# A change to a kernel

A Trainium2 kernel in Tile. Each change is traced through the code before it is run; then its result is given, and at the end why.

## The inputs

From the reference program:

~~~python
D_MODEL = 1024
BATCH = 1
SEQ = 512
DEPTH = 2
EPS = 1e-6
ROPE_THETA = 10000.0
D_FF = 2816
CONV_K = 4
BLOCK = 128
D_MIX = 2 * D_MODEL
SSD_WIDTH = D_MIX // 2
SSD_HEAD_DIM = 64
SSD_HEADS = SSD_WIDTH // SSD_HEAD_DIM
SSD_GROUPS = 2
SSD_STATE = 128
SSD_CONV_DIM = SSD_WIDTH + 2 * SSD_GROUPS * SSD_STATE
SSD_CHUNK = 128
ML_WIDTH = D_MIX - SSD_WIDTH
ML_HEADS = 4
ML_V_DIM = ML_WIDTH // ML_HEADS
ML_QK_DIM = ML_V_DIM // 2
ML_CHUNK = 128
HY_SPLITS = (SSD_WIDTH, SSD_CONV_DIM, SSD_HEADS, ML_HEADS * ML_QK_DIM, ML_HEADS * ML_QK_DIM,
             ML_WIDTH, ML_WIDTH, ML_HEADS, ML_HEADS)
HY_IN = sum(HY_SPLITS)
ATT_HEAD_DIM = 64
ATT_HEADS = D_MODEL // ATT_HEAD_DIM
IDX_HEADS = ATT_HEADS // 2
IDX_DIM = ATT_HEAD_DIM
TOPK_MAX = 256
SA_SPLITS = (ATT_HEADS * ATT_HEAD_DIM, ATT_HEAD_DIM, ATT_HEAD_DIM, IDX_HEADS * IDX_DIM, IDX_DIM, IDX_HEADS)
SA_IN = sum(SA_SPLITS)
N_EVEN = (DEPTH + 1) // 2
N_ODD = DEPTH // 2
~~~

The reference program's inputs, by name, type and shape:

~~~text
x: float32 [1, 512, 1024]
positions: int32 [1, 512]
ffn_norm: float32 [2, 2, 1024]
ffn_w_gate: float32 [2, 2, 1024, 2816]
ffn_w_up: float32 [2, 2, 1024, 2816]
ffn_w_down: float32 [2, 2, 2816, 1024]
mix_norm: float32 [2, 1024]
hy_w_in: float32 [1, 1024, 5656]
hy_conv_w: float32 [1, 4, 1536]
hy_conv_b: float32 [1, 1536]
hy_dt_bias: float32 [1, 16]
hy_a_log: float32 [1, 16]
hy_d_skip: float32 [1, 16]
hy_ssd_norm: float32 [1, 1024]
hy_igate_bias: float32 [1, 4]
hy_fgate_bias: float32 [1, 4]
hy_mlstm_norm: float32 [1, 1024]
hy_w_out: float32 [1, 2048, 1024]
sa_w_in: float32 [1, 1024, 1736]
sa_q_norm: float32 [1, 64]
sa_k_norm: float32 [1, 64]
sa_w_out: float32 [1, 1024, 1024]
~~~

## The kernel

This version passes the check below. Parts that the changes do not touch are left out, as marked.

~~~python
import math
from contextlib import ExitStack
from itertools import chain
import concourse.bass as bass
import concourse.tile as tile
from concourse import mybir
from concourse.masks import make_identity
F32 = mybir.dt.float32
F32R = mybir.dt.float32r
AF = mybir.ActivationFunctionType
ALU = mybir.AluOpType
AX = mybir.AxisListType
P = 128
T = 512
NB = T // P
D = 1024
KC = D // P
FF = 2816
EPS = 1e-6
ROPE_THETA = 10000.0
TOPK = 128
IDX_SCALE = 8 ** -0.5 * 64 ** -0.5
NOTCAUSAL, TAKEN = -3.0e38, -3.4e38
PI32 = 3.1415927410125732
ROUND = 1.5 * 2.0 ** 23
def _pieces(x, n, bits=11):
    out = []
    for _ in range(n):
        m, e = math.frexp(x)
        p = math.ldexp(round(math.ldexp(m, bits)), e - bits)
        out.append(p)
        x -= p
    return out
PERIODS = [(p, _pieces(p, 4)) for p in (2 * math.pi * 512, 2 * math.pi)]
NBIG, BIG = 15, 2056
def bigpad(s):
    n = 1
    for x in s[1:]:
        n *= x
    return (BIG // n, *s[1:])
def weave(main, filler, ratio):
    due = 0.0
    for _ in main:
        due += ratio
        while due >= 1.0:
            next(filler, None)
            due -= 1.0
    drain(filler)
def drain(steps):
    for _ in steps:
        pass
class Feat:
    def __init__(self, tiles):
        self.tiles = tiles
    def __getitem__(self, k):
        return self.tiles[k // 4][:, k % 4]
class Trunk:
    def __init__(self, tc, a, out):
        self.tc, self.nc, self.a, self.out = tc, tc.nc, a, out
    def slot(self, name, dt=F32, shape=(4, T)):
        return self.big.tile([P, *shape], dt, name=name, tag="big", padded_shape=[P, *bigpad(shape)])
    def feat(self, name, n, dt=F32):
        return Feat([self.slot(f"{name}{i}", dt) for i in range(n // 4)])
    def aux(self, name, shape):
        return self.ps_aux.tile([P, *shape], F32, name=name, tag="aux")
    def mmps(self, name, shape=(T,)):
        return self.ps_mm.tile([P, *shape], F32, name=name, tag="mm")
    def split(self, hi, lo, src, eng="act"):
        nc = self.nc
        if eng == "act":
            nc.scalar.activation(hi, src, AF.Copy)
        else:
            nc.vector.tensor_copy(hi, src)
        nc.vector.tensor_tensor(lo, src, hi.bitcast(F32), op=ALU.subtract)
    def whalf(self, raw, n, w):
        hi = self.whl.tile([P, n, w], F32R, name="whi", tag="whi", padded_shape=[P, 1024 // w, w] if 1024 % w == 0 else [P, n, 256])
        lo = self.whl.tile([P, n, w], F32R, name="wlo", tag="wlo", padded_shape=[P, 1024 // w, w] if 1024 % w == 0 else [P, n, 256])
        self.split(hi, lo, raw)
        return hi, lo
    def wraw_tile(self):
        return self.wraw.tile([P, KC, 256], F32, name="wraw", tag="wraw")
    def wload(self, src, lazy=False):
        n = src.shape[0] // P
        raw = self.wraw_tile()[:, 0:n, 0 : src.shape[1]]
        self.nc.sync.dma_start(raw, src.rearrange("(k p) n -> p k n", p=P))
        half = lambda h: self.whalf(raw[:, :, h * P : (h + 1) * P], n, P)
        return half if lazy else [half(h) for h in range(2)]
    def wcols(self, w, c0):
        return self.wload(w[:, c0 : c0 + 256])
    def mm3(self, out, l, r, start, stop):
        mm = self.nc.tensor.matmul
        mm(out, l[0], r[0], start=start, stop=False)
        mm(out, l[0], r[1], start=False, stop=False)
        mm(out, l[1], r[0], start=False, stop=stop)
    def gemm_feat(self, ps, w):
        for k in range(KC):
            self.mm3(ps, (w[0][:, k], w[1][:, k]), (self.xg[0][k], self.xg[1][k]), k == 0, k == KC - 1)
    def setup(self):
        nc, a = self.nc, self.a
        c = self.const
        self.ident = c.tile([P, P], F32, name="ident")
        make_identity(nc, self.ident)
        self.mhalf = c.tile([P, NB], F32, name="mhalf")
        nc.vector.memset(self.mhalf, -0.5)
        self.ones = c.tile([P, P], F32, name="ones")
        nc.vector.memset(self.ones, 1.0)
        self.ones1 = self.ones[:, 0:1]
        self.par = c.tile([P, P], F32, name="par")
        self.params(0, 48, ((0, 32, "ffn_norm", "l i (c p) -> (l i c) p"), (32, 48, "mix_norm", "l (c p) -> (l c) p")))
    def params(self, lo, hi, parts):
        nc = self.nc
        rows = self.tmp.tile([P, P], F32, name="prow", tag="t1")
        for r0, r1, name, form in parts:
            nc.scalar.dma_start(rows[r0 - lo : r1 - lo], self.a[name].rearrange(form, p=P))
        pt = self.aux("ptpar", (P,))
        nc.tensor.transpose(pt[:, 0 : hi - lo], rows[0 : hi - lo], self.ident[0 : hi - lo, 0 : hi - lo])
        nc.vector.tensor_copy(self.par[:, lo:hi], pt[:, 0 : hi - lo])
    def setup_hybrid(self):
        nc, a = self.nc, self.a
# ... lines 120 to 124 left out
        self.triu = c.tile([P, P], F32, name="triu")
        nc.gpsimd.affine_select(
            out=self.triu, in_=self.ones, pattern=[[1, P]], base=0, channel_multiplier=-1, compare_op=ALU.is_ge, fill=0.0
        )
        self.last = c.tile([P, P], F32, name="last")
        nc.gpsimd.affine_select(
            out=self.last, in_=self.ones, pattern=[[0, P]], base=-(P - 1), channel_multiplier=1, compare_op=ALU.is_ge,
            fill=0.0,
        )
    def gain(self, which, k):
        return self.par[:, which * KC + k : which * KC + k + 1]
    def convp(self, k, c):
        return self.par[:, 48 + k * 12 + c : 49 + k * 12 + c]
    def load_x(self, which, ahead=()):
        nc = self.nc
        xin = [self.slot(f"xin{i}", F32, (2, NB, 256)) for i in range(2)]
        first = []
        for i in range(4):
# ... lines 143 to 145 left out
            )
            if i < len(ahead):
                first.append(self.wload(ahead[i], lazy=True))
        for k in range(KC):
            pt = self.mmps("pxt")
            for b in range(NB):
                nc.tensor.transpose(
                    pt[:, b * P : (b + 1) * P],
                    xin[k // 4][:, (k // 2) % 2, b, (k % 2) * P : (k % 2 + 1) * P],
                    self.ident,
                )
            nc.vector.tensor_copy(self.xT[:, k], pt)
            if k % 2 and which is not None:
                self.prep(which, k - 1)
            if k == 1:
                first = [W(0) for W in first]
        return first
    def split_gain(self, hi, lo, src, g):
        nc = self.nc
        nc.scalar.activation(hi, src, AF.Copy, scale=g)
        nc.vector.scalar_tensor_tensor(lo, src, g, hi.bitcast(F32), op0=ALU.mult, op1=ALU.subtract)
    def prep(self, which, k):
# ... lines 168 to 170 left out
        for j in (k, k + 1):
            self.split_gain(self.xgn[0][j], self.xgn[1][j], self.xT[:, j], self.gain(which, j))
            if j == 0:
                self.ssq = self.tmp.tile([P, T], F32, name="ssq", tag="ssq", bufs=1)
                nc.scalar.activation(self.ssq, self.xT[:, j], AF.Square)
            else:
                sq = self.tmp.tile([P, T], F32, name="sq", tag="t1")
                nc.scalar.activation(sq, self.xT[:, j], AF.Square)
                nc.gpsimd.tensor_tensor(self.ssq, self.ssq, sq, op=ALU.add)
        if k == KC - 2:
            self.xg, self.pending = self.xgn, 2
    def rms_col(self, ssq, n):
        nc = self.nc
        ps = self.aux("pssq", (T,))
        for b in range(NB):
            nc.tensor.matmul(ps[:, b : b + 1], ssq[:, b * P : (b + 1) * P], self.ones1, start=True, stop=True)
        ms = self.small.tile([P, NB], F32, name="ms")
        nc.vector.tensor_scalar(ms, ps[:, 0:NB], 1.0 / n, EPS, op0=ALU.mult, op1=ALU.add)
        rcol = self.small.tile([P, NB], F32, name="rcol")
        nc.gpsimd.tensor_tensor(rcol, ms, self.mhalf, op=ALU.pow)
        return rcol
    def rows_of(self, cols, name="prow"):
        n = cols.shape[-1]
        pr = self.aux(name, (n, P))
        for b in range(n):
            self.nc.tensor.transpose(pr[:, b], cols[:, b : b + 1].to_broadcast([P, P]), self.ident)
        return pr
    def settle(self):
        nc = self.nc
        if self.pending == 2:
            self.rcol = self.rms_col(self.ssq, D)
        if self.pending == 1:
            self.rrow = self.small.tile([P, T], F32, name="rrow", tag="rrow", bufs=1)
            nc.scalar.activation(self.rrow, self.rows_of(self.rcol).rearrange("p a b -> p (a b)"), AF.Copy)
        self.pending = max(self.pending - 1, 0)
    def ffn(self, l, i, nxt, first=()):
# ... lines 207 to 210 left out
        for cp in range(nch // 2):
            c0 = cp * 256 + (P if first and not cp else 0)
            col = slice(c0, cp * 256 + 256)
            G = self.wload(wg[:, col], lazy=True)
            U = self.wload(wu[:, col], lazy=True)
            h = self.slot("hid", F32R)
            for m in range(2):
                pg, pu = self.mmps("pg"), self.mmps("pu")
                early = first and not cp
                self.gemm_feat(pg, first[0] if early and not m else G(0 if early else m))
                self.settle()
                self.gemm_feat(pu, first[1] if early and not m else U(0 if early else m))
                self.settle()
                t1 = self.tmp.tile([P, T], F32, name="t1", tag="t1")
                nc.vector.tensor_tensor(t1, pg, self.rrow, op=ALU.mult)
                nc.scalar.activation(t1, t1, AF.Silu)
                t2 = self.tmp.tile([P, T], F32, name="t2", tag="t2")
# ... lines 228 to 231 left out
        self.project(wd, hid, 0.5, nxt, ((0, 8), (8, 16), (16, 22)))
    def project(self, w, hid, scale, nxt, cuts, group=1):
        nc = self.nc
        first, last = cuts[0][0], cuts[-1][1] - 1
        for d0 in range(0, 4, group):
            dps = range(d0, d0 + group)
            po = {(dp, m): self.mmps("po") for dp in dps for m in range(2)}
            for c0, c1 in cuts:
                for dp in dps:
                    wt = self.wload(w[c0 * P : c1 * P, dp * 256 : (dp + 1) * 256], lazy=True)
                    for m in range(2):
                        hi, lo = wt(m)
                        for c in range(c0, c1):
                            self.mm3(po[dp, m], (hi[:, c - c0], lo[:, c - c0]), hid[c], c == first, c == last)
            for dp in dps:
                for m in range(2):
                    k = 2 * dp + m
                    if scale == 1.0:
                        nc.vector.tensor_tensor(self.xT[:, k], po[dp, m], self.xT[:, k], op=ALU.add)
                    else:
                        nc.vector.scalar_tensor_tensor(
                            self.xT[:, k], po[dp, m], scale, self.xT[:, k], op0=ALU.mult, op1=ALU.add
                        )
                if nxt is None:
                    self.store(dp)
                else:
                    self.prep(nxt, 2 * dp)
    def store(self, dp):
        nc = self.nc
        for b in range(0, NB, 2):
# ... lines 262 to 269 left out
            ot = self.tmp.tile([P, 2, 256], F32, name="ot", tag="t1")
# ... lines 271 to 274 left out
    def hybrid(self, nxt):
# ... lines 276 to 289 left out
        def projections():
            for t, c0, sc in ((q, Q0, 128 ** -0.5), (k, K0, 1.0)):
                for cp in range(2):
                    W = self.wload(w[:, c0 + cp * 256 : c0 + cp * 256 + 256], lazy=True)
# ... lines 294 to 329 left out
    def conv(self, w, X0, cp, xs, bc):
        nc = self.nc
        W = self.wload(w[:, X0 + cp * 256 : X0 + cp * 256 + 256], lazy=True)
        for m in range(2):
# ... lines 334 to 337 left out
            u = self.tmp.tile([P, 4 + T], F32, name="u", tag="e1")
            nc.gpsimd.memset(u[:, 0:4], 0.0)
            nc.vector.tensor_tensor(u[:, 4:], ps, self.rrow, op=ALU.mult)
            acc = self.tmp.tile([P, T], F32, name="acc", tag="e2")
# ... lines 342 to 351 left out
    def gate(self, w, Z0, xs, hid):
        nc = self.nc
        for grp in range(2):
            for cp in range(2):
                c0 = Z0 + grp * 512 + cp * 256
                W = self.wload(w[:, c0 : c0 + 256], lazy=True)
                for m in range(2):
# ... lines 359 to 361 left out
                    t1 = self.tmp.tile([P, T], F32, name="t1", tag="t1")
# ... lines 363 to 365 left out
                    if c % 4 == 0:
                        ssq = self.tmp.tile([P, T], F32, name="ssq", tag="ssq", bufs=1)
                        nc.scalar.activation(ssq, xs[c], AF.Square)
                    else:
                        sq = self.tmp.tile([P, T], F32, name="sq", tag="t2")
# ... lines 371 to 375 left out
            r = self.tmp.tile([P, T], F32, name="rgrp", tag="ssq", bufs=1)
# ... lines 377 to 383 left out
    def gemm_tok(self, w, c0, n, evac):
        pad = 512 if n > 256 else 256
        kr, kh = 2048 // pad, 1024 // pad
        ps = [self.mmps("ptok", (pad,)) for _ in range(NB)]
        for k0 in range(0, KC, kr):
            raw = self.wraw.tile([P, kr, n], F32, name="wraw", tag="wraw", padded_shape=[P, kr, pad])
            self.nc.sync.dma_start(
                raw, w[k0 * P : (k0 + kr) * P, c0 : c0 + n].rearrange("(k p) n -> p k n", p=P)
            )
            for k1 in range(0, kr, kh):
                W = self.whalf(raw[:, k1 : k1 + kh], kh, n)
                for b in range(NB):
                    tok = slice(b * P, (b + 1) * P)
                    for j in range(kh):
                        k = k0 + k1 + j
                        self.mm3(
                            ps[b][:, 0:n],
                            (self.xg[0][k][:, tok], self.xg[1][k][:, tok]),
                            (W[0][:, j], W[1][:, j]),
                            k == 0,
                            k == KC - 1,
                        )
                    if k == KC - 1:
                        evac(b, ps[b][:, 0:n])
                self.settle()
                yield
    def gates(self, w, cols, g):
# ... lines 411 to 422 left out
        gbias = self.gsm.tile([P, 24], F32, name="gbias", tag="gbias")
        nc.vector.tensor_copy(gbias, vec[:, 0, 0:24])
        nega = self.gsm.tile([P, 16], F32, name="nega", tag="nega")
        nc.scalar.activation(nega, vec[:, 0, 24:40], AF.Exp)
        nc.vector.tensor_scalar(nega, nega, -1.0, None, op0=ALU.mult)
        self.dskip = self.gsm.tile([P, KC], F32, name="dskip", tag="dskip")
        nc.vector.tensor_copy(self.dskip, vec[:, 1, 0:KC])
        W = self.whalf(raw, KC, P)
        ps = self.mmps("pgate")
# ... lines 432 to 434 left out
        t = self.tmp.tile([P, T], F32, name="gt", tag="t1")
        nc.vector.tensor_tensor(t, ps, self.rrow, op=ALU.mult)
# ... lines 437 to 439 left out
        st = lambda name, n: self.gsm.tile([P, NB, n], F32, name=name, tag=name)
        tt, ts, stt = nc.vector.tensor_tensor, nc.vector.tensor_scalar, nc.vector.scalar_tensor_tensor
# ... lines 442 to 447 left out
        nc.scalar.activation(u, u, AF.Exp, scale=-1.0)
        ts(s, u, 2.0, None, op0=ALU.add)
# ... lines 450 to 457 left out
        stt(p, y, 0.0, p, op0=ALU.max, op1=ALU.add)
# ... lines 459 to 480 left out
        pr = self.aux("pur", (P,))
        nc.tensor.transpose(pr[0:16], uu.rearrange("p a b -> p (a b)"), self.ident)
        ur = self.gsm.tile([16, 2, P], F32, name="gur", tag="gur")
# ... lines 484 to 505 left out
        nc.scalar.activation(em, em, AF.Exp, scale=-1.0)
        g.update(u=uu, ms=ms, mt=mt, aa=aa, wk=wk, em=em)
    def ssd(self, xs, bc, g):
# ... lines 509 to 520 left out
        def block(c):
# ... lines 522 to 533 left out
            cbs[c] = self.tmp.tile([P, 2, P], F32, name="cb", tag="cb")
            nc.scalar.activation(cbs[c], pcb, AF.Copy)
        def decays(c, q):
            tok, hs, n = slice(c * P, (c + 1) * P), slice(4 * q, 4 * q + 4), q // 2
            rows = self.rows_of(g["acs"][:, c, hs], "pacs")
            e = self.tmp.tile([P, 4, P], F32, name="e", tag="e1")
# ... lines 540 to 548 left out
            ce = self.tmp.tile([P, 4, P], F32, name="ce", tag="e2")
            nc.scalar.activation(ce, rows, AF.Exp)
            tt(ce, ce, bc[:, 2 + n, tok].unsqueeze(1).to_broadcast([P, 4, P]), op=ALU.mult)
            return e, ce
        def outputs(c, q, e, ce):
            tok = slice(c * P, (c + 1) * P)
            xdc = xd[c // 2][:, c % 2]
            py = self.aux("py", (2, P))
            for j in range(4):
                hd = 4 * q + j
                o = py[(hd % 2) * 64 : (hd % 2 + 1) * 64, j // 2]
                nc.tensor.matmul(o, xdc[:, hd], e[:, j], start=True, stop=(c == 0))
                if c:
                    nc.tensor.matmul(o, st[:, hd], ce[:, j], start=False, stop=True)
            for j in range(2):
                f = 2 * q + j
                nc.vector.scalar_tensor_tensor(
                    xs[f][:, tok], xs[f][:, tok], self.dskip[:, f : f + 1], py[:, j], op0=ALU.mult, op1=ALU.add
                )
        def state(c):
            xdc = xd[c // 2][:, c % 2]
            xe = self.tmp.tile([P, 16, 64], F32, name="xe", tag="xe", bufs=1)
            tt(xe, xdc, g["de"][:, c].unsqueeze(2).to_broadcast([P, 16, 64]), op=ALU.mult)
            new = st if c else self.tmp.tile([P, 16, 64], F32, name="hst", tag="hst", bufs=1)
            if c:
                tt(new, st, g["dc"][:, c].unsqueeze(2).to_broadcast([P, 16, 64]), op=ALU.mult)
            for n in range(2):
                psl = self.aux("psl", (8, 64))
                nc.tensor.matmul(psl, btok[:, c, n], xe[:, 8 * n : 8 * n + 8], start=True, stop=True)
                o = new[:, 8 * n : 8 * n + 8]
                if c:
                    tt(o, o, psl, op=ALU.add)
                else:
                    nc.vector.tensor_copy(o, psl)
            return new
        steps = [(c, q) for c in range(NB) for q in range(4)]
        block(0)
        ahead = decays(0, 0)
        for i, (c, q) in enumerate(steps):
            now = ahead
            if i + 1 < len(steps):
                if q == 3:
                    block(c + 1)
                ahead = decays(*steps[i + 1])
            yield
            outputs(c, q, *now)
            if q == 3 and c < NB - 1:
                st = state(c)
    def mlstm(self, q, k, v, og, g):
        nc = self.nc
        tt = nc.vector.tensor_tensor
        ktok = self.slot("ktok", F32, (NB, 4, P))
        st = None
        def weights(c):
            tok = slice(c * P, (c + 1) * P)
            if c < NB - 1:
                pk = self.aux("pkt", (4, P))
                for h in range(4):
                    nc.tensor.transpose(pk[:, h], k[:, h, tok], self.ident)
                tt(ktok[:, c], pk, g["wk"][:, c].unsqueeze(2).to_broadcast([P, 4, P]), op=ALU.mult)
            rows = self.rows_of(g["mt"][:, c], "pmt")
            e = self.tmp.tile([P, 4, P], F32, name="e", tag="e1")
            tt(e, g["u"][:, c].unsqueeze(2).to_broadcast([P, 4, P]), rows, op=ALU.subtract)
            nc.gpsimd.affine_select(
                out=e, in_=e, pattern=[[0, 4], [1, P]], base=0, channel_multiplier=-1, compare_op=ALU.is_ge,
                fill=-1.0e30,
            )
            nc.scalar.activation(e, e, AF.Exp)
            pS = self.aux("pS", (4, P))
            for h in range(4):
                nc.tensor.matmul(pS[:, h], k[:, h, tok], q[:, h, tok], start=True, stop=True)
            tt(e, e, pS, op=ALU.mult)
            if c == 0:
                return e, None
            qs = self.tmp.tile([P, 4, P], F32, name="qs", tag="e2")
            tt(qs, g["ms"][:, c].unsqueeze(2).to_broadcast([P, 4, P]), rows, op=ALU.subtract)
            nc.scalar.activation(qs, qs, AF.Exp)
            tt(qs, qs, q[:, :, tok], op=ALU.mult)
            return e, qs
        ahead = weights(0)
        for c in range(NB):
            e, qs = ahead
            if c < NB - 1:
                ahead = weights(c + 1)
            yield
            vc, oc = v[c // 2][:, c % 2], og[c // 2][:, c % 2]
            ev = self.gsm.tile([P, 4, 4], F32, name="gev", tag="gev", bufs=2)
            den, ss, rd, r = (ev[:, i] for i in range(4))
            for h in range(4):
                pn = self.aux("pn", (257,))
                nc.tensor.matmul(pn, e[:, h], vc[:, h], start=True, stop=(c == 0))
                if c:
                    nc.tensor.matmul(pn, qs[:, h], st[:, h], start=False, stop=True)
                nc.scalar.activation(den[:, h : h + 1], pn[:, 256:257], AF.Copy)
                sq = self.tmp.tile([P, 256], F32, name="hsq", tag="t2")
                nc.scalar.activation(sq, pn[:, 0:256], AF.Square, accum_out=ss[:, h : h + 1])
                tt(oc[:, h], oc[:, h], pn[:, 0:256], op=ALU.mult)
                if h == 1:
                    yield
            if c < NB - 1:
                new = st if c else self.tmp.tile([P, 4, 257], F32, name="cst", tag="hst", bufs=1)
                for h in range(4):
                    pc = self.aux("pc", (257,))
                    nc.tensor.matmul(pc, ktok[:, c, h], vc[:, h], start=True, stop=True)
                    if c:
                        nc.vector.scalar_tensor_tensor(
                            new[:, h], st[:, h], g["aa"][:, c, h : h + 1], pc, op0=ALU.mult, op1=ALU.add
                        )
                    else:
                        nc.vector.tensor_copy(new[:, h], pc)
                st = new
# ... lines 660 to 663 left out
            tt(r, r, rd, op=ALU.mult)
            nc.vector.tensor_scalar(r, r, 1.0 / 256, EPS, op0=ALU.mult, op1=ALU.add)
            nc.gpsimd.tensor_tensor(r, r, self.mhalf, op=ALU.pow)
            tt(r, r, rd, op=ALU.mult)
            tt(oc, oc, r.unsqueeze(2).to_broadcast([P, 4, 256]), op=ALU.mult)
    def rope_tables(self):
        nc, a = self.nc, self.a
        tab = self.slot("tab", F32, (6, NB, 64))
        s = self.slot("angs", F32, (8, NB, 32))
        pi = self.gsm.tile([P, NB], mybir.dt.int32, name="posi", tag="posi")
        nc.scalar.dma_start(pi, a["positions"].rearrange("e (b p) -> p (e b)", p=P))
        pos = self.gsm.tile([P, NB], F32, name="pos", tag="pos")
        nc.vector.tensor_copy(pos, pi)
        inv = self.gsm.tile([P, 32], F32, name="inv", tag="inv")
        for i in range(32):
            nc.gpsimd.memset(inv[:, i : i + 1], ROPE_THETA ** (-2.0 * i / 64))
        g = self.gsm.tile([P, 2, 64], F32, name="qkg", tag="qkg")
        nc.scalar.dma_start(g[:, 0], a["sa_q_norm"].partition_broadcast(P))
        nc.scalar.dma_start(g[:, 1], a["sa_k_norm"].partition_broadcast(P))
        tt, ts, stt = nc.vector.tensor_tensor, nc.vector.tensor_scalar, nc.vector.scalar_tensor_tensor
        ang, k = s[:, 0], s[:, 1]
        tt(ang, pos.unsqueeze(2).to_broadcast([P, NB, 32]), inv.unsqueeze(1).to_broadcast([P, NB, 32]), op=ALU.mult)
        for period, parts in PERIODS:
            ts(k, ang, 1.0 / period, ROUND, op0=ALU.mult, op1=ALU.add)
            ts(k, k, ROUND, None, op0=ALU.subtract)
            for c in parts:
                stt(ang, k, -c, ang, op0=ALU.mult, op1=ALU.add)
        ts(ang, ang, PI32, -PI32, op0=ALU.min, op1=ALU.max)
        ab = s[:, 2]
        stt(ab, ang, -1.0, ang, op0=ALU.mult, op1=ALU.max)
        ts(ab, ab, -1.0, PI32 / 2, op0=ALU.mult, op1=ALU.add)
        for h in range(2):
            half = slice(h * 32, h * 32 + 32)
            nc.scalar.activation(tab[:, 0, :, half], ab, AF.Sin)
            nc.scalar.activation(tab[:, 1, :, half], ang, AF.Sin)
        for i in range(2):
            for j in range(2):
                tt(tab[:, 2 + 2 * i + j], tab[:, j], g[:, i].unsqueeze(1).to_broadcast([P, NB, 64]), op=ALU.mult)
        return tab
    def rope(self, x, n, cos, sin, pool=False):
        nc = self.nc
        tt = nc.vector.tensor_tensor
        p1 = self.tmp.tile([P, n, 64], F32, name="p1", tag="xe", bufs=1)
        p2 = self.tmp.tile([P, n, 64], F32, name="p2", tag="hst", bufs=1)
        (nc.gpsimd if pool else nc.vector).tensor_tensor(p2, x, sin.unsqueeze(1).to_broadcast([P, n, 64]), op=ALU.mult)
        tt(p1, x, cos.unsqueeze(1).to_broadcast([P, n, 64]), op=ALU.mult)
        tt(x[:, :, 0:32], p1[:, :, 0:32], p2[:, :, 32:64], op=ALU.subtract)
        tt(x[:, :, 32:64], p2[:, :, 0:32], p1[:, :, 32:64], op=ALU.add)
    def attention(self, nxt):
        nc, a = self.nc, self.a
        tt, ts, stt = nc.vector.tensor_tensor, nc.vector.tensor_scalar, nc.vector.scalar_tensor_tensor
        w = a["sa_w_in"][0]
        K0, NI = 1024, 712
        V, QI, KI, WI = 64, 128, 640, 704
        tab = self.rope_tables()
        causal = self.tmp.tile([P, P], F32, name="causal", tag="cb")
        nc.gpsimd.memset(causal, 0.0)
        nc.gpsimd.affine_select(
            out=causal, in_=causal, pattern=[[-1, P]], base=0, channel_multiplier=1, compare_op=ALU.is_ge, fill=-1.0e30
        )
        mh16 = self.gsm.tile([P, 16], F32, name="mh16", tag="mh16")
        nc.gpsimd.memset(mh16, -0.5)
        pr = [self.slot("pr", F32, (2, NI)) for _ in range(2)]
        def put(b, c0, n, ps):
            nc.scalar.activation(pr[b // 2][:, b % 2, c0 : c0 + n], ps, AF.Copy, scale=self.rcol[:, b : b + 1])
        for c0, n in ((0, 512), (512, 200)):
            drain(self.gemm_tok(w, K0 + c0, n, lambda b, ps, c0=c0, n=n: put(b, c0, n, ps)))
        q = [self.slot("q", F32, (2, D)) for _ in range(2)]
        def queries():
            for h in range(2):
                yield from self.gemm_tok(w, h * 512, 512, lambda b, ps, h=h: nc.scalar.activation(
                    q[b // 2][:, b % 2, h * 512 : (h + 1) * 512], ps, AF.Copy, scale=self.rcol[:, b : b + 1]))
        kT = self.slot("kT", F32, (2, T))
        kk = self.slot("kk", F32, (NB, 2, P))
        qiT = self.slot("qiT", F32, (NB, 4, P))
        score = self.slot("score", F32, (3, T))
        mask = [causal] + [score[:, j - 1, 0 : (j + 1) * P] for j in range(1, NB)]
        kss = self.gsm.tile([P, NB], F32, name="kss", tag="kss")
        def indexer():
            for b in range(NB):
                t = pr[b // 2][:, b % 2]
                self.rope(t[:, QI : QI + 576].rearrange("p (n d) -> p n d", d=64), 9, tab[:, 0, b], tab[:, 1, b], True)
                sq = self.tmp.tile([P, 64], F32, name="ksq", tag="t1")
                nc.scalar.activation(sq, t[:, 0:64], AF.Square, accum_out=kss[:, b : b + 1])
                kn = kss[:, b : b + 1]
                ts(kn, kn, 1.0 / 64, EPS, op0=ALU.mult, op1=ALU.add)
                nc.gpsimd.tensor_tensor(kn, kn, mh16[:, 0:1], op=ALU.pow)
                ts(t[:, 0:64], t[:, 0:64], kn, None, op0=ALU.mult)
                self.rope(t[:, 0:64].rearrange("p (n d) -> p n d", d=64), 1, tab[:, 4, b], tab[:, 5, b])
                for i, c0 in ((0, 0), (1, KI)):
                    nc.gpsimd.tensor_copy(
                        kk[:, b, i].rearrange("p (r d) -> p r d", r=2),
                        t[:, c0 : c0 + 64].unsqueeze(1).to_broadcast([P, 2, 64]),
                    )
                ts(t[:, WI : WI + 8], t[:, WI : WI + 8], IDX_SCALE, None, op0=ALU.mult)
                pq = self.aux("pqi", (4, P))
                for i in range(4):
                    nc.tensor.transpose(pq[:, i], t[:, QI + i * P : QI + (i + 1) * P], self.ident)
                nc.scalar.activation(qiT[:, b], pq, AF.Copy)
                pk = self.aux("pkk", (2, P))
                for i in range(2):
                    nc.tensor.transpose(pk[:, i], kk[:, b, i], self.ident)
                nc.scalar.activation(kT[:, :, b * P : (b + 1) * P], pk, AF.Copy)
                yield
                if b == 0:
                    continue
                n, sc = (b + 1) * P, mask[b]
                for h in range(8):
                    hp = slice((h % 2) * 64, (h % 2 + 1) * 64)
                    ps = self.aux("psc", (T,))
                    nc.tensor.matmul(ps[:, 0:n], qiT[hp, b, h // 2], kT[hp, 1, 0:n], start=True, stop=True)
                    rl = self.tmp.tile([P, T], F32, name="rl", tag="e2")
                    nc.scalar.activation(rl[:, 0:n], ps[:, 0:n], AF.Relu)
                    wh = t[:, WI + h : WI + h + 1]
                    if h == 0:
                        ts(sc, rl[:, 0:n], wh, None, op0=ALU.mult)
                    else:
                        stt(sc, rl[:, 0:n], wh, sc, op0=ALU.mult, op1=ALU.add)
                    if h == 3:
                        yield
                nc.gpsimd.affine_select(
                    out=sc[:, b * P : n], in_=sc[:, b * P : n], pattern=[[-1, P]], base=0, channel_multiplier=1,
                    compare_op=ALU.is_ge, fill=NOTCAUSAL,
                )
                yield
        weave(indexer(), queries(), 0.8)
        best = [self.topk(mask[j], j) if j else iter(()) for j in range(NB)]
        drain(best[1])
        qT = [self.slot("qT", F32, (2, 8, P)) for _ in range(2)]
        qn = self.gsm.tile([P, NB, 16], F32, name="qn", tag="qn")
        o = [self.feat("oh", KC, F32R), self.feat("ol", KC, F32R)]
        def prepare(b):
            x = q[b // 2][:, b % 2]
            x3 = x.rearrange("p (n d) -> p n d", d=64)
            sq = self.tmp.tile([P, 16, 64], F32, name="qsq", tag="xe", bufs=1)
            nc.scalar.activation(sq, x3, AF.Square)
            nc.vector.tensor_reduce(qn[:, b], sq, axis=AX.X, op=ALU.add)
            ts(qn[:, b], qn[:, b], 64 * EPS, None, op0=ALU.add)
            nc.gpsimd.tensor_tensor(qn[:, b], qn[:, b], mh16, op=ALU.pow)
            self.rope(x3, 16, tab[:, 2, b], tab[:, 3, b], True)
            for h in range(2):
                pq = self.aux("pqt", (4, P))
                for i in range(4):
                    nc.tensor.transpose(pq[:, i], x[:, (4 * h + i) * P : (4 * h + i + 1) * P], self.ident)
                nc.scalar.activation(qT[b // 2][:, b % 2, 4 * h : 4 * h + 4], pq, AF.Copy)
        def weights(b, g8, par):
            n = (b + 1) * P
            hp = slice(par * 64, par * 64 + 64)
            p = self.slot("p", F32, (4, T))
            st = self.gsm.tile([P, 4, 4], F32, name="st", tag="gst", bufs=4)
            mx, nm, sm, rs = (st[:, i] for i in range(4))
            r = qn[:, b].rearrange("p (a two) -> p two a", two=2)[:, par, 4 * g8 : 4 * g8 + 4]
            for i in range(4):
                ps = self.mmps("pqk")
                nc.tensor.matmul(
                    ps[:, 0:n], qT[b // 2][hp, b % 2, 4 * g8 + i], kT[hp, 0, 0:n], start=True, stop=True
                )
                nc.vector.tensor_tensor_reduce(
                    p[:, i, 0:n], ps[:, 0:n], mask[b], scale=1.0, scalar=-3.0e38, op0=ALU.add, op1=ALU.max,
                    accum_out=mx[:, i : i + 1],
                )
            stt(nm, mx, -1.0, r, op0=ALU.mult, op1=ALU.mult)
            for i in range(4):
                nc.scalar.activation(
                    p[:, i, 0:n], p[:, i, 0:n], AF.Exp, bias=nm[:, i : i + 1], scale=r[:, i : i + 1],
                    accum_out=sm[:, i : i + 1],
                )
            nc.vector.reciprocal(rs, sm)
            for i in range(4):
                nc.gpsimd.tensor_scalar(p[:, i, 0:n], p[:, i, 0:n], rs[:, i : i + 1], 0.0, op0=ALU.mult, op1=ALU.add)
            return p
        def values(b, g8, p):
            po = self.aux("po", (4, P))
            for s in range(b + 1):
                pT = []
                for par in range(2):
                    pt = self.aux("ppt", (4, P))
                    for i in range(4):
                        nc.tensor.transpose(pt[:, i], p[par][:, i, s * P : (s + 1) * P], self.ident)
                    pT.append(self.tmp.tile([P, 4, P], F32, name="pT", tag=f"e{par + 1}"))
                    if par:
                        nc.vector.tensor_copy(pT[par], pt)
                    else:
                        nc.scalar.activation(pT[par], pt, AF.Copy)
                for par in range(2):
                    nc.tensor.matmul(
                        po[par * 64 : par * 64 + 64], pr[s // 2][:, s % 2, V : V + 64], pT[par],
                        start=(s == 0), stop=(s == b),
                    )
            tok = slice(b * P, (b + 1) * P)
            oh, ol = (x.tiles[g8][:, :, tok] for x in o)
            nc.scalar.activation(oh, po, AF.Copy)
            tt(ol, po, oh.bitcast(F32), op=ALU.subtract)
        def heads():
            steps = [(b, g8) for b in range(NB) for g8 in range(2)]
            prepare(0)
            prepare(1)
            ahead = [weights(*steps[0], par) for par in range(2)]
            for i, (b, g8) in enumerate(steps):
                p, ahead = ahead, []
                for par in range(2):
                    if i + 1 < len(steps):
                        drain(best[steps[i + 1][0]])
                        ahead.append(weights(*steps[i + 1], par))
                    if par and g8 == 0 and b + 2 < NB:
                        prepare(b + 2)
                    yield
                values(b, g8, p)
        weave(heads(), chain(*best), 3.5)
        self.project(a["sa_w_out"][0], [(o[0][k], o[1][k]) for k in range(KC)], 1.0, nxt, ((0, 4), (4, 8)), 2)
    def topk(self, sc, j):
        nc = self.nc
        for r in range(TOPK // 8):
            m8 = self.gsm.tile([P, 8], F32, name="m8", tag=f"m8{j}", bufs=2)
            nc.vector.max(m8, sc)
            nc.vector.match_replace(sc, m8, sc, TAKEN)
            if r == TOPK // 8 - 1:
                nc.vector.tensor_scalar(sc, sc, 0.5 * (NOTCAUSAL + TAKEN), -1.0e30, op0=ALU.is_gt, op1=ALU.mult)
            yield
    STAGES = ("ffn00", "mix0", "ffn01", "ffn10", "mix1", "ffn11")
    NORM = dict(ffn00=0, ffn01=1, ffn10=2, ffn11=3, mix0=4, mix1=5)
    def run(self, stages=STAGES):
        tc = self.tc
        with ExitStack() as ctx:
            pool = lambda n, b, **k: ctx.enter_context(tc.tile_pool(name=n, bufs=b, **k))
            PS = dict(space=bass.MemoryType.PSUM)
# ... lines 890 to 894 left out
            self.whl = pool("whlp", 2)
            self.tmp = pool("tmp", 2)
            self.big = pool("bigp", NBIG)
            self.ps_mm = pool("ps_mm", 4, **PS)
            self.ps_aux = pool("ps_aux", 4, **PS)
            self.xT = self.res.tile([P, KC, T], F32, name="xT")
            self.setup()
            norms = [self.NORM[s] for s in stages] + [None]
            first = []
            if stages[0].startswith("ffn"):
                l, i = int(stages[0][3]), int(stages[0][4])
                first = self.load_x(norms[0], [self.a[n][l, i][:, 0:P] for n in ("ffn_w_gate", "ffn_w_up")])
            else:
                self.load_x(norms[0])
            self.setup_hybrid()
            for s, nxt in zip(stages, norms[1:]):
# ... lines 911 to 913 left out
                elif s == "mix0":
                    self.hybrid(nxt)
                else:
                    self.attention(nxt)
def trunk_kernel(tc, a, out):
    Trunk(tc, a, out).run()
_INS = [
# ... lines 921 to 924 left out
def kernel(**inputs):
    import numpy as np
    import concourse.bacc as bacc
    from concourse.bass_utils import run_bass_kernel_spmd
    nc = bacc.Bacc("TRN2", target_bir_lowering=False, num_devices=1)
    arrays, aps = {}, {}
    for name in _INS:
        v = np.ascontiguousarray(inputs[name])
        arrays[f"in_{name}"] = v
        aps[name] = nc.dram_tensor(f"in_{name}", v.shape, mybir.dt.from_np(v.dtype), kind="ExternalInput").ap()
    out = nc.dram_tensor("out_y", (1, T, D), F32, kind="ExternalOutput").ap()
# ... lines 936 to 940 left out
~~~

## The check

Each version is built for the chip and then run in the instruction-level simulator with its race detector on. The run must end, and the outputs must be finite and agree with the reference within bounds. A version can fail by a data race, a semaphore race, a deadlock, NaN or inf, wrong values, a read of memory that it has not written, or a refusal by the build. The simulator fills memory that was never written with NaN and refuses most reads of bytes that still belong to an earlier tile. Tile gives a tile its slot at its first write; tiles of one tag take their slots in the order in which the code first writes them, while other ready work may be reordered; a deadlock over slots is found when the kernel is built.

## Change 1, to the kernel above

~~~diff
--- before.py
+++ after.py
@@ -32,14 +32,15 @@
         x -= p
     return out
 PERIODS = [(p, _pieces(p, 4)) for p in (2 * math.pi * 512, 2 * math.pi)]
+WEAVE = ((0.4, 0.6), (3.5,))
 NBIG, BIG = 15, 2056
 def bigpad(s):
     n = 1
     for x in s[1:]:
         n *= x
     return (BIG // n, *s[1:])
-def weave(main, filler, ratio):
-    due = 0.0
+def weave(main, filler, ratio, lead=0.0):
+    due = lead
     for _ in main:
         due += ratio
         while due >= 1.0:
@@ -729,83 +730,93 @@
         for c0, n in ((0, 512), (512, 200)):
             drain(self.gemm_tok(w, K0 + c0, n, lambda b, ps, c0=c0, n=n: put(b, c0, n, ps)))
         q = [self.slot("q", F32, (2, D)) for _ in range(2)]
-        def queries():
-            for h in range(2):
-                yield from self.gemm_tok(w, h * 512, 512, lambda b, ps, h=h: nc.scalar.activation(
-                    q[b // 2][:, b % 2, h * 512 : (h + 1) * 512], ps, AF.Copy, scale=self.rcol[:, b : b + 1]))
+        def queries(h):
+            yield from self.gemm_tok(w, h * 512, 512, lambda b, ps: nc.scalar.activation(
+                q[b // 2][:, b % 2, h * 512 : (h + 1) * 512], ps, AF.Copy, scale=self.rcol[:, b : b + 1]))
         kT = self.slot("kT", F32, (2, T))
         kk = self.slot("kk", F32, (NB, 2, P))
         qiT = self.slot("qiT", F32, (NB, 4, P))
         score = self.slot("score", F32, (3, T))
         mask = [causal] + [score[:, j - 1, 0 : (j + 1) * P] for j in range(1, NB)]
         kss = self.gsm.tile([P, NB], F32, name="kss", tag="kss")
+        def rotate(b):
+            t = pr[b // 2][:, b % 2]
+            sq = self.tmp.tile([P, 64], F32, name="ksq", tag="t1")
+            nc.scalar.activation(sq, t[:, 0:64], AF.Square, accum_out=kss[:, b : b + 1])
+            kn = kss[:, b : b + 1]
+            ts(kn, kn, 1.0 / 64, EPS, op0=ALU.mult, op1=ALU.add)
+            nc.gpsimd.tensor_tensor(kn, kn, mh16[:, 0:1], op=ALU.pow)
+            self.rope(t[:, QI : QI + 576].rearrange("p (n d) -> p n d", d=64), 9, tab[:, 0, b], tab[:, 1, b], True)
+            ts(t[:, 0:64], t[:, 0:64], kn, None, op0=ALU.mult)
+            self.rope(t[:, 0:64].rearrange("p (n d) -> p n d", d=64), 1, tab[:, 4, b], tab[:, 5, b])
+            for i, c0 in ((0, 0), (1, KI)):
+                nc.gpsimd.tensor_copy(
+                    kk[:, b, i].rearrange("p (r d) -> p r d", r=2),
+                    t[:, c0 : c0 + 64].unsqueeze(1).to_broadcast([P, 2, 64]),
+                )
+            ts(t[:, WI : WI + 8], t[:, WI : WI + 8], IDX_SCALE, None, op0=ALU.mult)
+        def turn(b):
+            t = pr[b // 2][:, b % 2]
+            pq = self.aux("pqi", (4, P))
+            for i in range(4):
+                nc.tensor.transpose(pq[:, i], t[:, QI + i * P : QI + (i + 1) * P], self.ident)
+            nc.scalar.activation(qiT[:, b], pq, AF.Copy)
+            pk = self.aux("pkk", (2, P))
+            for i in range(2):
+                nc.tensor.transpose(pk[:, i], kk[:, b, i], self.ident)
+            nc.scalar.activation(kT[:, :, b * P : (b + 1) * P], pk, AF.Copy)
+        def scores(b):
+            t = pr[b // 2][:, b % 2]
+            n, sc = (b + 1) * P, mask[b]
+            for h in range(8):
+                hp = slice((h % 2) * 64, (h % 2 + 1) * 64)
+                ps = self.aux("psc", (T,))
+                nc.tensor.matmul(ps[:, 0:n], qiT[hp, b, h // 2], kT[hp, 1, 0:n], start=True, stop=True)
+                rl = self.tmp.tile([P, T], F32, name="rl", tag="e2")
+                nc.scalar.activation(rl[:, 0:n], ps[:, 0:n], AF.Relu)
+                wh = t[:, WI + h : WI + h + 1]
+                if h == 0:
+                    ts(sc, rl[:, 0:n], wh, None, op0=ALU.mult)
+                else:
+                    stt(sc, rl[:, 0:n], wh, sc, op0=ALU.mult, op1=ALU.add)
+                if h == 3:
+                    yield
+            nc.gpsimd.affine_select(
+                out=sc[:, b * P : n], in_=sc[:, b * P : n], pattern=[[-1, P]], base=0, channel_multiplier=1,
+                compare_op=ALU.is_ge, fill=NOTCAUSAL,
+            )
+            yield
         def indexer():
+            rotate(0)
+            rotate(1)
             for b in range(NB):
-                t = pr[b // 2][:, b % 2]
-                self.rope(t[:, QI : QI + 576].rearrange("p (n d) -> p n d", d=64), 9, tab[:, 0, b], tab[:, 1, b], True)
-                sq = self.tmp.tile([P, 64], F32, name="ksq", tag="t1")
-                nc.scalar.activation(sq, t[:, 0:64], AF.Square, accum_out=kss[:, b : b + 1])
-                kn = kss[:, b : b + 1]
-                ts(kn, kn, 1.0 / 64, EPS, op0=ALU.mult, op1=ALU.add)
-                nc.gpsimd.tensor_tensor(kn, kn, mh16[:, 0:1], op=ALU.pow)
-                ts(t[:, 0:64], t[:, 0:64], kn, None, op0=ALU.mult)
-                self.rope(t[:, 0:64].rearrange("p (n d) -> p n d", d=64), 1, tab[:, 4, b], tab[:, 5, b])
-                for i, c0 in ((0, 0), (1, KI)):
-                    nc.gpsimd.tensor_copy(
-                        kk[:, b, i].rearrange("p (r d) -> p r d", r=2),
-                        t[:, c0 : c0 + 64].unsqueeze(1).to_broadcast([P, 2, 64]),
-                    )
-                ts(t[:, WI : WI + 8], t[:, WI : WI + 8], IDX_SCALE, None, op0=ALU.mult)
-                pq = self.aux("pqi", (4, P))
-                for i in range(4):
-                    nc.tensor.transpose(pq[:, i], t[:, QI + i * P : QI + (i + 1) * P], self.ident)
-                nc.scalar.activation(qiT[:, b], pq, AF.Copy)
-                pk = self.aux("pkk", (2, P))
-                for i in range(2):
-                    nc.tensor.transpose(pk[:, i], kk[:, b, i], self.ident)
-                nc.scalar.activation(kT[:, :, b * P : (b + 1) * P], pk, AF.Copy)
                 yield
-                if b == 0:
-                    continue
-                n, sc = (b + 1) * P, mask[b]
-                for h in range(8):
-                    hp = slice((h % 2) * 64, (h % 2 + 1) * 64)
-                    ps = self.aux("psc", (T,))
-                    nc.tensor.matmul(ps[:, 0:n], qiT[hp, b, h // 2], kT[hp, 1, 0:n], start=True, stop=True)
-                    rl = self.tmp.tile([P, T], F32, name="rl", tag="e2")
-                    nc.scalar.activation(rl[:, 0:n], ps[:, 0:n], AF.Relu)
-                    wh = t[:, WI + h : WI + h + 1]
-                    if h == 0:
-                        ts(sc, rl[:, 0:n], wh, None, op0=ALU.mult)
-                    else:
-                        stt(sc, rl[:, 0:n], wh, sc, op0=ALU.mult, op1=ALU.add)
-                    if h == 3:
-                        yield
-                nc.gpsimd.affine_select(
-                    out=sc[:, b * P : n], in_=sc[:, b * P : n], pattern=[[-1, P]], base=0, channel_multiplier=1,
-                    compare_op=ALU.is_ge, fill=NOTCAUSAL,
-                )
-                yield
-        weave(indexer(), queries(), 0.8)
+                turn(b)
+                if b + 2 < NB:
+                    rotate(b + 2)
+                if b:
+                    yield from scores(b)
+        weave(indexer(), queries(0), *WEAVE[0])
         best = [self.topk(mask[j], j) if j else iter(()) for j in range(NB)]
-        drain(best[1])
         qT = [self.slot("qT", F32, (2, 8, P)) for _ in range(2)]
         qn = self.gsm.tile([P, NB, 16], F32, name="qn", tag="qn")
         o = [self.feat("oh", KC, F32R), self.feat("ol", KC, F32R)]
-        def prepare(b):
-            x = q[b // 2][:, b % 2]
+        def prepare(b, h):
+            x = q[b // 2][:, b % 2, h * 512 : (h + 1) * 512]
             x3 = x.rearrange("p (n d) -> p n d", d=64)
-            sq = self.tmp.tile([P, 16, 64], F32, name="qsq", tag="xe", bufs=1)
+            r = qn[:, b, 8 * h : 8 * h + 8]
+            sq = self.tmp.tile([P, 8, 64], F32, name="qsq", tag="t2")
             nc.scalar.activation(sq, x3, AF.Square)
-            nc.vector.tensor_reduce(qn[:, b], sq, axis=AX.X, op=ALU.add)
-            ts(qn[:, b], qn[:, b], 64 * EPS, None, op0=ALU.add)
-            nc.gpsimd.tensor_tensor(qn[:, b], qn[:, b], mh16, op=ALU.pow)
-            self.rope(x3, 16, tab[:, 2, b], tab[:, 3, b], True)
-            for h in range(2):
-                pq = self.aux("pqt", (4, P))
-                for i in range(4):
-                    nc.tensor.transpose(pq[:, i], x[:, (4 * h + i) * P : (4 * h + i + 1) * P], self.ident)
-                nc.scalar.activation(qT[b // 2][:, b % 2, 4 * h : 4 * h + 4], pq, AF.Copy)
+            nc.vector.tensor_reduce(r, sq, axis=AX.X, op=ALU.add)
+            ts(r, r, 64 * EPS, None, op0=ALU.add)
+            nc.gpsimd.tensor_tensor(r, r, mh16[:, 0:8], op=ALU.pow)
+            self.rope(x3, 8, tab[:, 2, b], tab[:, 3, b], True)
+        def turn_queries(b, h):
+            pq = self.aux("pqt", (4, P))
+            for i in range(4):
+                c0 = h * 512 + i * P
+                nc.tensor.transpose(pq[:, i], q[b // 2][:, b % 2, c0 : c0 + P], self.ident)
+            nc.scalar.activation(qT[b // 2][:, b % 2, 4 * h : 4 * h + 4], pq, AF.Copy)
         def weights(b, g8, par):
             n = (b + 1) * P
             hp = slice(par * 64, par * 64 + 64)
@@ -854,22 +865,33 @@
             oh, ol = (x.tiles[g8][:, :, tok] for x in o)
             nc.scalar.activation(oh, po, AF.Copy)
             tt(ol, po, oh.bitcast(F32), op=ALU.subtract)
+        steps = [(0, 0), (1, 0), (0, 1), (1, 1), (2, 0), (2, 1), (3, 0), (3, 1)]
         def heads():
-            steps = [(b, g8) for b in range(NB) for g8 in range(2)]
-            prepare(0)
-            prepare(1)
-            ahead = [weights(*steps[0], par) for par in range(2)]
-            for i, (b, g8) in enumerate(steps):
+            second = queries(1)
+            prepare(0, 0)
+            next(second)
+            prepare(1, 0)
+            turn_queries(0, 0)
+            ahead = [weights(0, 0, par) for par in range(2)]
+            drain(best[1])
+            for i, (b, h) in enumerate(steps):
+                if i < 2:
+                    next(second)
+                if i == 2:
+                    drain(second)
+                    prepare(0, 1)
                 p, ahead = ahead, []
+                if i + 2 < len(steps) and steps[i + 2] != (0, 1):
+                    prepare(*steps[i + 2])
+                if i + 1 < len(steps):
+                    drain(best[steps[i + 1][0]])
+                    turn_queries(*steps[i + 1])
                 for par in range(2):
                     if i + 1 < len(steps):
-                        drain(best[steps[i + 1][0]])
                         ahead.append(weights(*steps[i + 1], par))
-                    if par and g8 == 0 and b + 2 < NB:
-                        prepare(b + 2)
                     yield
-                values(b, g8, p)
-        weave(heads(), chain(*best), 3.5)
+                values(b, h, p)
+        weave(heads(), chain(*best), *WEAVE[1])
         self.project(a["sa_w_out"][0], [(o[0][k], o[1][k]) for k in range(KC)], 1.0, nxt, ((0, 4), (4, 8)), 2)
     def topk(self, sc, j):
         nc = self.nc
~~~

### Trace

1. The hunks, in order.
   - `WEAVE` is new, and `weave` takes `lead`.
   - `queries(h)` handles one half of `q`. It still uses four `mm` PSUM tiles plus `wraw`, `whi` and `wlo`.
   - The indexer is split into `rotate` (tags t1, xe, hst; `pr`, `kss`, `kk`), `turn` (aux; `qiT`, `kT`) and `scores` (aux, e2; `score`).
   - `drain(best[1])` moves into `heads`.
   - `prepare(b, h)` takes 8 heads, with sq `[P, 8, 64]` in tag t2, and `turn_queries(b, h)` does the transposes through aux.
   - `steps` is reordered, and `heads` runs `queries(1)` piecewise as `second`.

2. First weave. `indexer` yields once per block plus twice for b=1..3, which makes 10 yields. With lead 0.6 and ratio 0.4, `due` totals 4.6, so `queries(0)` is advanced four times and then drained. The first halves of `q[0]` and `q[1]` are complete when `weave` returns.

3. Indexer order.
   - `rotate(0)` and `rotate(1)` precede `turn(0)`, and `rotate(2)` follows `turn(0)`. For b=3, `rotate(3)` comes at b=1, two trips before `turn(3)`.
   - `scores(1)` reads `kT[hp, 1, 0:256]`, which `turn(0)` and `turn(1)` wrote.
   - `scores(3)` reads 512 columns, and `turn(3)` has written the last 128 of them.
   - `t[:, WI+h]` is scaled in `rotate`. The square of `t[:, 0:64]` still precedes its scaling. Each byte has a writer.

4. Operands.
   - `mh16[:, 0:8]` against `r` is `[P, 8]` on both sides.
   - The `x` slice is 512 wide, so `x3` is `[P, 8, 64]`, matching sq. sq takes 2048 bytes, no more than the t2 tile `[P, T]` F32.
   - GpSimd works only on SBUF here, as the Trainium skill's "PSUM — Partial Sum Buffer" requires.
   - These operands are legal.

5. How many advances does `second` need? With n=512, pad is 512, kr is 4 and kh is 2. The segments cover k=0,1, then 2,3, then 4,5, then 6,7, with one yield after each. `evac` runs only under `if k == KC - 1`, so `q[..., 512:1024]` is written only in the fourth segment.

6. Running `heads`.
   - Before the loop: `prepare(0, 0)`, segment 1, `prepare(1, 0)`, `turn_queries(0, 0)`, then `weights(0, 0, par)`. These read first halves only.
   - i=0: `next(second)` runs segment 2. `steps[2]` is (0,1), so its prepare is skipped. `turn_queries(1, 0)` and `weights(1, 0)` read prepared data. Then comes `values(0, 0)`.
   - i=1: `next(second)` runs segment 3. The condition `if i == 2` is false, so no evacuation has been written. `steps[3]` is (1,1), and it differs from (0,1), so `prepare(1, 1)` is called.

7. Does anything else write `q[0][:, 1, 512:1024]` before that call? `queries(0)` uses h=0 and writes columns 0:512. `prepare(1, 0)` rotates columns 0:512. The only writer is the evacuation of `queries(1)`, traced at i=2 through `drain(second)`. `nc.scalar.activation(sq, x3, AF.Square)` therefore reads 2048 bytes per partition that this tile has not written. Dependencies follow the code's order, so the scheduler makes the later write wait for this read. It does not turn the pair into write then read.

8. The same trip continues with `turn_queries(*steps[2])`, that is (0, 1). It transposes `q[0][:, 0, 512:1024]`, which is also unwritten. `prepare(0, 1)` is traced only at i=2, so `weights(0, 1)` also reads `qn[:, 0, 8:16]` before its first write. At i=2 the evacuation then overwrites what `prepare(1, 1)` rotated. `turn_queries(1, 1)` would transpose raw values there.

9. What do the unwritten bytes hold? `q` comes from `slot`, tag big, with 15 slots shared by every earlier stage. A slot in use earlier leaves bytes owned by the earlier tile, and the simulator refuses that read. A never-used slot would hold NaN. Both are reads of memory that this version has not written.

10. Can the build deadlock first?
   - The four `ptok` tiles fill the 4-slot `mm` tag from segment 1 on, and `weights(0, 0)` asks for `pqk` in that tag.
   - Segments 2 to 4 need only wraw, whi, wlo and the `ptok` tiles already held, so they may be ordered ahead of the waiting matmul.
   - The faulty reads add an edge. Evacuation b=0 must follow the transpose of `turn_queries(0, 1)`. That aux tile comes after the aux tiles of `values(0, 0)`, and those need `pqk`.
   - `ptok` 2 and 3 evacuate into `q[1]`, which has no such reader. `ptok` 1 waits only on `prepare(1, 1)`, which needs t2, xe and hst.
   - Slots come from a free pool, so three can free and feed `pqk`. On that reading the cycle does not close. If slots were handed out strictly in rotation, it would close, so a deadlock remains possible.

11. Big slots.
   - Before the loop, pr 2, q 2, tab, kT, score and qT 2 are live, which is 9. Adding p for two steps makes 13.
   - At i=2 the first o tiles bring it to 11, and two p pairs make 15. `values(0, 1)` frees two before `oh` and `ol` of its group are written, so it stays at 15.
   - At i=3 the p tiles of (2,0) wait for `values(1, 1)`. That call needs no further big tile and may be ordered first. The count fits.

12. Top-k order. `drain(best[1])` runs before the first `weights(1, ...)` at i=0. `best[2]` drains at i=3 and `best[3]` at i=5, each before its mask is used. This closes.

13. Weighing. The reads in steps 7 and 8 occur on every schedule, because their only writer is traced one trip later. The slot deadlock needs an allocation rule that the text does not suggest. In a virgin slot the same reads would meet the NaN fill. The forecast is a refused read of `q`'s second half at i=1, before `drain(second)` has filled it.

Verdict before the run: it reads memory that it has not written, or goes out of bounds (chance of passing: 3 in 100).

### Result

The version read memory that it had not written, or went out of bounds.

~~~text
RuntimeError: Attempt to read data for sbuf tensor q_10326 (id: 1101) accessed memory that's potentially conflicting with
  - hid_8746 (line 62, 
~~~

## Trying a fix

Steps 7 to 9 found it: `q_10326` (id 1101) is a `q` tile, `hid_8746` an earlier big-slot owner. The message is cut after "(line 62,". `if i == 2` must become `i == 1`, because both second-half uses start there.

~~~diff
--- before.py
+++ after.py
@@ -876,7 +876,7 @@
             drain(best[1])
             for i, (b, h) in enumerate(steps):
-                if i < 2:
+                if i == 0:
                     next(second)
-                if i == 2:
+                if i == 1:
                     drain(second)
                     prepare(0, 1)
~~~

All four second-half evacuations and `prepare(0, 1)` now precede `prepare(1, 1)` and `turn_queries(0, 1)`. The evacuations no longer wait on a premature reader, so the four `ptok` tiles can free `mm` slots for `pqk`, and the failing version already built with harder edges. The big count still peaks at 15, with the p tiles of (2,0) waiting for `values(1, 1)`. Slot pressure is the remaining risk, and it looks small. Chance of passing: 88 in 100.

The patched version passed the check.

The pass confirms that every second half is written before its readers; the patched version was not run on a chip. It cures the fault and gives up only some spacing: the fourth segment and `prepare(0, 1)` move from i=2 to i=1. No other place needs mending. The forecast's "with the p tiles of (2,0) waiting for `values(1, 1)`" is false: 7 older tiles, 4 of `o` and 4 of p fit 15 slots.

## Why change 1 failed

The deciding rule comes from the code together with the stated check: in straight code, a read traced before its only writer gets no data from it, because Tile keeps the traced order of conflicting accesses. Before the change, the first `weave` drained all of `queries()` before `heads` began. The message does not say which read stopped the run.

A chip would be harmed too (not run): stale bytes for block 0, and unrotated queries where `turn_queries(1, 1)` follows the late evacuation.

The trace in hindsight. Steps 5 to 8 decided it, and they hold when recounted, as do the 10 yields and the `due` of 4.6 in step 2.

Step 11 is false in its counts, though 15 is the true peak of the kinds of tile it lists. Neither it nor the counts here include the tiles of `self.xg`, which `second` reads until it is drained. The lines that make them are left out, so the number of big slots wanted before the drain may be higher. `qT[1]` is first written by `turn_queries(2, 0)` at i=3, so 8 of the listed tiles are live before the loop and 12 with two p pairs. The first `o` tiles are written by `values(0, 0)` at i=0, not at i=2. At i=2, once `turn_queries(1, 1)` has released `q[0]`, 7 older tiles, 2 of `o` and 4 of p make 13, not 15.

Step 11 is also false in "At i=3 the p tiles of (2,0) wait for `values(1, 1)`". `qT[0]` has its last use in `weights(1, 1, par)` at i=2, so the older tiles are again 7 once `qT[1]` is written. With 4 of `o` and 2 of p they make 13, and both new p tiles fit.

Step 10 left a possible deadlock, resting on a guess about slot rotation. The failing version built and reached a read, which settles that doubt for it. The patched version also shows that its own slot demand can be met.

To carry over. When a generator that fills a buffer is advanced piecewise among its consumers, count the `next` calls up to the segment that contains the write, and see that this call or drain comes, in the code's order, before the first instruction of any kind that reads that range.
